# A change to a kernel

A Trainium2 kernel in raw Bass. Each change is traced through the code before it is run; then its result is given, and at the end why.

## The inputs

From the reference program:

~~~python
D_MODEL = 1024
BATCH = 1
SEQ = 256
DEPTH = 2
N_MIXERS = 2
PLE_DIM = 256
FFN_HIDDEN = ((8 * D_MODEL // 3 + 255) // 256) * 256
DA_HEADS = 8
DA_HEAD_DIM = D_MODEL // (2 * DA_HEADS)
Q_BLOCK = 128
NA_HEADS = 16
NA_HEAD_DIM = D_MODEL // NA_HEADS
GRID_W = 64
NA_KR = 8
NA_KC = 16
NORM_EPS = 1e-6
SUBLN_EPS = 1e-5
DEPTH_2 = 1
N_META = 16
D_MIX = D_MODEL
HEAD_DIM = 64
D_ATTN = D_MIX // 2
N_ATTN_HEADS = D_ATTN // HEAD_DIM
D_CONV = D_MIX - D_ATTN
N_CONV_GROUPS = D_CONV // HEAD_DIM
CONV_WIDTH = 3
D_FF = 4 * D_MODEL
EPS = 1e-5
NEG_INF = -1e30
D_IN_PROJ = 3 * D_ATTN + N_ATTN_HEADS + 3 * D_CONV
_drawn_inputs = setup_inputs
def setup_inputs(seed=0):
    out = dict(first_inputs(seed))
    for name, value in second_inputs(seed + 1).items():
        if name != "x":
            out[name + "_2"] = value
    return out
def setup_inputs(seed=0):
    import zlib
    import numpy as np
    out = dict(_drawn_inputs(seed))
    spreads = {}
    factors = {'norm_ple': 4.416,
     'da_lambda_k1': 8.0,
     'da_lambda_q2': 8.0,
     'out_norm_g_2': 3.834,
     'norm_mlp_g_2': 3.586,
     'final_norm_g_2': 2.697}
    for name, (base, spread) in spreads.items():
        noise = np.random.default_rng([zlib.crc32(name.encode()), seed]).standard_normal(out[name].shape)
        drawn = base * np.exp(spread * noise) if base else spread * noise
        out[name] = __import__('jax').numpy.asarray(drawn.astype(out[name].dtype))
    for name, factor in factors.items():
        out[name] = (out[name] * factor).astype(out[name].dtype)
    return out
~~~

## The kernel

This version passes the check below. Parts that the changes do not touch are left out, as marked.

~~~python
import math
from contextlib import ExitStack
import concourse.bass as bass
from concourse import mybir
ALU = mybir.AluOpType
ACT = mybir.ActivationFunctionType
F32 = mybir.dt.float32
F32R = mybir.dt.float32r
I32 = mybir.dt.int32
AX_X = mybir.AxisListType.X
P = 128
D = 1024
S = 256
TB = S // P
META = 16
T = META + S
KD = D // P
X0 = 64
XP = X0 + S
UNIT = 2048
RAW = 4
RING = 4
# ... lines 23 to 34 left out
class Order:
    def __init__(self, sem, keys):
        self.sem = sem
        self.place = {k: n + 1 for n, k in enumerate(keys)}
        assert len(self.place) == len(keys)
    def nth(self, *key):
        return self.place[key]
def two_blocks_kernel(nc, t, out):
    ctx = ExitStack()
    with ctx:
        def sb(name, shape, dt=F32):
            return ctx.enter_context(nc.sbuf_tensor(name, shape, dt))
        def sem(name):
            return ctx.enter_context(nc.semaphore(name))
# ... lines 49 to 62 left out
        PARTS = [("q", 0), ("k", 0), ("v", 0), ("k", 1), ("v", 1), ("q", 2), ("k", 2), ("v", 2), ("q", 3), ("k", 3), ("v", 3)]
# ... lines 64 to 98 left out
        for kh in range(2):
# ... lines 100 to 112 left out
        raw = sb("raw", [P, RAW, UNIT])
        wh = sb("wh", [P, RING, UNIT], F32R)
        wl = sb("wl", [P, RING, UNIT], F32R)
        h = sb("h", [P, TB, D])
        hn = sb("hn", [P, TB, D])
        xh = sb("xh", [P, KD, XP], F32R)
        xl = sb("xl", [P, KD, XP], F32R)
# ... lines 120 to 130 left out
        ident = sb("ident", [P, P])
# ... lines 132 to 148 left out
        gain_cols = sb("gain_cols", [P, KD])
# ... lines 150 to 158 left out
        bank = [ctx.enter_context(nc.psum_tensor(f"bank{i}", [P, 512], F32)) for i in range(8)]
# ... lines 160 to 201 left out
        def tok(b):
            return slice(X0 + b * P, X0 + (b + 1) * P)
        NORMS = ["mix0", "ffn0", "ple0", "mix1", "ffn1", "ple1", "fin1", "mix2", "ffn2", "fin2"]
        BC = [(b, c) for b in range(2) for c in range(2)]
        CB = [(b, c) for c in range(2) for b in range(2)]
        TURNS = []
        for l in range(3):
            TURNS += [(f"mix{l}", *k) for k in CB] + ([("meta", 0, 0)] if l == 0 else [])
            TURNS += [(f"att{l}", b, c) for c in range(2) for b in range(2)]
            TURNS += [(f"ffn{l}", *k) for k in CB]
            if l < 2:
                TURNS += [(f"ple{l}", *k) for k in CB]
        SQ, NRM = [], []
        for n in NORMS:
            if n == "fin1":
                SQ += [(m, b, c) for c in range(2) for m in ("fin1", "mix2") for b in range(2)]
                NRM += [(m, b, c) for c in range(2) for b in range(2) for m in ("fin1", "mix2")]
            elif n != "mix2":
                SQ += [(n, *k) for k in (BC if n == "mix0" else CB)]
                NRM += [(n, *k) for k in (CB if n in LATER else BC)] if n != "mix0" else []
            if n == "mix0":
                SQ.append(("meta", 0, 0))
                NRM.append(("meta", 0, 0))
        ATT = [(l, i) for l in range(3) for i in range(16)]
        ITS = [(l, j, b) for l in range(3) for j in range(ffn_shape[l][0]) for b in range(2)]
        s_raw = [sem(f"raw_landed{i}") for i in range(RAW)]
        s_hi = sem("unit_hi")
        s_lo = sem("unit_lo")
        s_used = sem("unit_used")
        sumsq = Order(sem("sumsq"), SQ)
# ... lines 232 to 239 stand in the diff
        diag_ready = Order(sem("diag_ready"), [("mix0",), ("mix1",), ("mix2",)])
        r_spread = Order(sem("r_spread"), [("mix0",), ("mix1",), ("mix2",)])
        r_ready = Order(sem("r_ready"), [("mix0",), ("mix1",), ("mix2",)])
        k_ready = Order(sem("k_ready"), QUARTERS + [(2, 0), (2, 1)])
        v_ready = Order(sem("v_ready"), QUARTERS + [(2, c) for c in range(3)])
        scored = Order(sem("scored"), ATT)
        shifted = Order(sem("shifted"), ATT)
        exped = Order(sem("exped"), ATT)
        mixed = Order(sem("mixed"), [(0, i) for i in range(16)])
        p_turned = Order(sem("p_turned"), ATT)
        p_copied = Order(sem("p_copied"), ATT)
        valued = Order(sem("valued"), ATT)
        o_out0 = Order(sem("o_out0"), [(0, g) for g in range(4)])
        o_out = Order(sem("o_out"), [(1, g) for g in range(4)] + [(2, g) for g in range(2)])
        head_sq = Order(sem("head_sq"), [(0, 0), (0, 1), (0, 2), (0, 3), (2, 0), (2, 1)])
        heads = Order(sem("heads"), [(0, c, b) for c in range(2) for b in range(2)] + [(2, 0), (2, 1)])
        emb_turned = Order(sem("emb_turned"), [(l,) for l in range(2)])
        emb_hi = Order(sem("emb_hi"), [(l,) for l in range(2)])
        emb_lo = Order(sem("emb_lo"), [(l,) for l in range(2)])
        pp_done = Order(sem("pp_done"), [(l,) for l in range(2)])
        pp_ready = Order(sem("pp_ready"), [(l, b) for l in range(2) for b in range(2)])
# ... lines 261 to 264 left out
        summed = Order(sem("summed"), SUMS)
        gate_e = Order(sem("gate_e"), [(l, n, b) for l in range(2) for n in range(2) for b in range(2)])
# ... lines 267 to 270 left out
        added = Order(sem("added"), RES)
        up_done = Order(sem("up_done"), [(l, j) for l in range(3) for j in range(ffn_shape[l][0])])
        act_e = Order(sem("act_e"), ITS)
        act_a = Order(sem("act_a"), ITS)
        a_turned = Order(sem("a_turned"), ITS)
        a_hi = Order(sem("a_hi"), ITS)
        a_lo = Order(sem("a_lo"), ITS)
# ... lines 278 to 281 left out
        s_x = [sem(f"x_landed{b}") for b in range(TB)]
        s_gain = [sem(f"gain_landed{i}") for i in range(2)]
        s_first = [sem(f"first_unit_landed{k}") for k in range(4)]
        s_gain_first = sem("gain_first_landed")
        s_gturned = sem("gain_first_turned")
        s_gcols = sem("gain_cols_ready")
# ... lines 288 to 308 left out
        s_rkeys = sem("r_keys_ready")
        s_qcopied = sem("q_copied")
        s_kcopied = sem("k_copied")
        s_cdone = sem("c_blocks_done")
        s_udone = sem("u_blocks_done")
        s_bdone = sem("b_first_half_done")
        s_c = sem("c_over_rms")
        s_cu = sem("cu_ready")
        s_y = sem("y_ready")
        s_ysq = sem("y_squared")
        s_ysum = sem("y_squares_summed")
        s_yroot = sem("y_roots_ready")
        s_yspread = sem("y_roots_spread")
        s_ynormed = sem("y_normed")
        s_residual = sem("residual_normed")
        s_store = sem("stored")
        def used(eng, u):
            eng.wait_ge(s_used, u + 1)
        def wait(eng, order, *key):
# ... lines 328 to 333 stand in the diff
            if name in ("att0", "att1") and c == 0:
                return bank[b]
            return bank[6 + b]
        def up_bank(j, b):
            return bank[2 * b] if j == 0 else bank[4 + b]
        def pp_bank(b, n):
            return bank[4 + n] if b == 0 else bank[2 * n]
        SLOTS = 12
        STEPS = [[]] + [[s] for s in range(8)] + [[], [8], [9], [10], [11], [], [], [12], [13]]
        TAIL = 14
        def part_of_slot(slot):
            return PARTS[2 + slot // 2]
        def part_bank(part, c):
            return bank[(PARTS.index((part, c)) + 1) % 4]
        GROUP = (4, 4, 8)
        STEPS_2 = [[], [0], [1, 2]] + [[2 * n - 3, 2 * n - 2] for n in range(3, 11)] + [[]] * 4
        PROB_2 = (0, 256, 640, 896)
        def prob_2(s, n):
            flat = prob[:, :, :].rearrange("p a b -> p (a b)")
# ... lines 353 to 355 left out
        def head_rows(half):
            return slice(64 * half, 64 * half + 64)
# ... lines 358 to 361 left out
        def _(sp):
            for b in range(TB):
                sp.dma_start(h[:, b, :], t["x"][0].rearrange("(b p) n -> p b n", p=P)[:, b, :]).then_inc(s_x[b], 16)
            for i in range(NU):
                if i >= RAW:
                    sp.wait_ge(s_lo, split_count(i - RAW))
                dst = raw[:, i % RAW, :]
                dst = dst.rearrange("p (k n) -> p k n", n=units[i][-1][1])
                if i == 0:
                    for k in range(4):
                        sp.dma_start(dst[:, k, :], units[0][0][2][:, k, :]).then_inc(s_first[k], 16)
                    continue
                for c0, c1, src in units[i]:
                    sp.dma_start(dst[:, :, c0:c1], src).then_inc(s_raw[i % RAW], 16)
# ... lines 376 to 379 left out
        landed = []
        count = [0] * RAW
        for i in range(NU):
            count[i % RAW] += 16 * len(units[i]) if i else 0
            landed.append(count[i % RAW])
        @block.gpsimd
        def _(pool):
# ... lines 387 to 398 left out
            link(nc.gpsimd.memset(ident[:, :], 0.0))
            nc.gpsimd.affine_select(out=ident[:, :], in_=ident[:, :], compare_op=ALU.not_equal, fill=1.0, base=0,
# ... lines 401 to 407 left out
            pool.wait_ge(s_raw[1], landed[1])
# ... lines 409 to 412 left out
            with nc.allow_non_contiguous_dma("biases and convolution weights, a few KB"):
# ... lines 414 to 418 left out
                for at in (0, 64):
                    pool.dma_start(bf[at:at + 8, :], t["b_f_2"].rearrange("a h -> h a")).then_inc(s_small, 16)
# ... lines 421 to 456 left out
            wait(pool, turned, "mix1", 1, 1)
# ... lines 458 to 500 left out
        def _(act):
            own = [0]
            split = [0]
# ... lines 504 to 507 left out
            def split_to(n):
                while split[0] < min(n, NU):
                    i = split[0]
                    act.wait_ge(s_raw[i % RAW], landed[i])
                    if i >= RING:
                        used(act, i - RING)
                    nc.scalar.activation(wh[:, i % RING, :], raw[:, i % RAW, :], ACT.Copy).then_inc(s_hi, 1)
                    split[0] += 1
            def square(name, b, c, junk, src=h):
                i = 4 * NORMS.index(name) + 2 * b + c
                nc.scalar.activation(junk, src[:, b, 512 * c:512 * c + 512], ACT.Square, scale=D ** -0.5,
                                     accum_out=stat[:, i:i + 1]).then_inc(sumsq.sem, 1)
            def squares_and_turns(stage, name, c):
                for b in range(TB):
                    i = 2 * c + b
                    wait(act, added, stage, c, b)
                    square(name, b, c, prob[:, i, :] if i < 3 else pt[:, 0, :])
                    turn_hi(name, b, c)
            def turn_hi(name, b, c):
                wait(act, turned, name, b, c)
                nc.scalar.activation(xh[:, 4 * c:4 * c + 4, tok(b)],
                                     turn_bank(name, b, c)[:, :].rearrange("p (k s) -> p k s", k=4),
                                     ACT.Copy).then_inc(turned_hi.sem, 1)
# ... lines 531 to 561 stand in the diff
                    square("mix0", b, c, hn[:, b, 512 * c:512 * c + 512])
            act.wait_ge(s_meta, 32)
            nc.scalar.activation(meta_n, meta_s, ACT.Square, scale=D ** -0.5,
                                 accum_out=stat[0:META, 40:41]).then_inc(sumsq.sem, 1)
            split_to(4)
            wait(act, turned, "meta", 0, 0)
            nc.scalar.activation(xh[:, :, X0 - META:X0], bank[6][:, 0:P].rearrange("p (k s) -> p k s", k=KD),
                                 ACT.Copy).then_inc(turned_hi.sem, 1)
            act.wait_ge(s_lamr, 1)
            nc.scalar.activation(lam[:, 2:4], lam[:, 0:2], ACT.Exp).then_inc(s_lamr, 1)
            def exponentials(l, s):
                if s >= 16:
                    return
                g, b = s // 2, s % 2
                wait(act, shifted, l, s)
                if l < 2:
                    for m in range(2):
                        ins = nc.scalar.activation(prob[:, s % 3, 256 * m:256 * m + 256], prob[:, s % 3, 256 * m:256 * m + 256],
                                                   ACT.Exp, scale=-1.0, bias=row_neg[:, s % 3, m:m + 1],
                                                   accum_out=row_sum[:, b, 2 * g + m:2 * g + m + 1])
                    ins.then_inc(exped.sem, 1)
                else:
                    n = META + P * (b + 1)
                    nc.scalar.activation(prob_2(s, n), prob_2(s, n), ACT.Exp, scale=-1.0,
                                         bias=row_neg[:, s % 4, 0:1],
                                         accum_out=row_sum[:, b, g:g + 1]).then_inc(exped.sem, 1)
            def copy_turned(l, i):
# ... lines 589 to 594 left out
                nc.scalar.activation(pt[:, i % 2, 0:n], bank[6][:, 0:n], ACT.Copy).then_inc(p_copied.sem, 1)
            def attention_step(l, s):
# ... lines 597 to 603 left out
                if l == 0 and 0 <= e < 16 and e % 4 == 3:
                    g = e // 4
                    wait(act, valued, 0, e)
                    nc.scalar.activation(hn[:, :, 256 * g:256 * g + 256],
                                         bank[7][:, :].rearrange("p (b n) -> p b n", b=TB), ACT.Copy).then_inc(o_out0.sem, 1)
# ... lines 609 to 613 left out
                    for b in range(TB):
                        for m in range(2):
                            at, col = P * (2 * b + m), 4 * b + 2 * (g % 2) + m
                            ins = nc.scalar.activation(p_in[:, at:at + P], hn[:, b, P * (2 * g + m):P * (2 * g + m + 1)],
                                                       ACT.Square, accum_out=hst_m[:, 8 * (g // 2) + col:8 * (g // 2) + col + 1])
                    ins.then_inc(head_sq.sem, 1)
            def spread_root(name, src):
                wait(act, r_spread, name)
                nc.scalar.activation(r_cols[:, META:T], src[:, 0:S], ACT.Copy).then_inc(r_ready.sem, 1)
            def feed_forward(l):
                n_it, kt, dn = ffn_shape[l]
                name = f"ffn{l}"
                for j in range(n_it):
# ... lines 627 to 631 left out
                    for b in range(TB):
# ... lines 633 to 638 left out
                        if l < 2:
                            ins = nc.scalar.activation(e_s[:, b, 0:256], up_bank(j, b)[:, 0:256], ACT.Tanh,
                                                       scale=r_half[:, LATER.index(name), b:b + 1])
# ... lines 642 to 645 left out
                    for b in range(TB):
                        wait(act, a_turned, l, j, b)
                        nc.scalar.activation(ah[:, 0:256 * kt].rearrange("p (k s) -> p k s", s=S)[:, :, b * P:(b + 1) * P],
                                             bank[6 + b][:, 0:kt * P].rearrange("p (k s) -> p k s", s=P),
                                             ACT.Copy).then_inc(a_hi.sem, 1)
                split_to(first["down", l, n_it - 1] + dn + 3)
            for l in range(LAYERS):
                def q_out(c):
# ... lines 654 to 656 left out
                    for m in range(2 * c, 2 * c + (4 if c == 0 else 2)):
                        ins = nc.scalar.activation(q_t[:, m, :], q_t[:, m, :], ACT.Identity, scale=HEAD_SCALE,
                                                   bias=bias_q8[:, m:m + 1])
                    ins.then_inc(q_ready.sem, 1)
                def v_copy(c):
                    used(act, first["v", 0, c])
                    cols = slice(256 * c, 256 * c + 256)
                    for b in range(TB):
                        ins = nc.scalar.activation(v_s[:, b, cols], part_bank("v", c)[:, S * b:S * b + S], ACT.Copy,
                                                   scale=rstd[:, b:b + 1])
# ... lines 667 to 669 left out
                spread_root(f"mix{l}", bank[4])
# ... lines 671 to 673 left out
                nc.scalar.activation(ah[:, 512:1024], bank[6][:, :], ACT.Copy).then_inc(emb_hi.sem, 1)
# ... lines 675 to 694 left out
                def pp_out(b):
# ... lines 696 to 701 left out
                    for n in range(2):
                        ins = nc.scalar.activation(pp[:, b, 512 * n:512 * n + 512], pp_bank(b, n)[:, :], ACT.Copy, scale=0.5)
# ... lines 704 to 710 left out
                for n in range(2):
                    u = first["gate", l] + 2 * n
                    if n == 1:
                        turns_hi(f"mix{l + 1}", 0)
                    else:
                        split_to(u + 5)
                    for b in range(TB):
# ... lines 718 to 726 left out
                        nc.scalar.activation(prob[:, b, :], bank[2 * b + 1 if n == 0 else 4 + b][:, :], ACT.Tanh,
                                             scale=r_half[:, LATER.index(name), b:b + 1]).then_inc(gate_e.sem, 1)
# ... lines 729 to 733 left out
                    if l == 1:
                        for b in range(TB):
                            wait(act, normed, "fin1", b, n)
                            at = 2 * T + 512 * (2 * n + b)
                            square("mix2", b, n, b_reg[:, at:at + 512], w1)
                turns_hi(f"mix{l + 1}", 1)
# ... lines 740 to 742 left out
            for b in range(TB):
                ins = nc.scalar.activation(h[:, b, :], w1[:, b, :], ACT.Copy, scale=r_one[:, b:b + 1])
# ... lines 745 to 748 left out
            for half in range(2):
                rows = head_rows(half)
                for m in range(2):
                    ins = nc.scalar.activation(qx[rows, 4 * m + half:4 * m + half + 3:2, :],
                                               bank[m][rows, :].rearrange("p (g s) -> p g s", g=2), ACT.Copy, scale=HEAD_SCALE)
# ... lines 754 to 757 left out
            for half in range(2):
                rows = head_rows(half)
                for m in range(4):
                    ins = nc.scalar.activation(kx[rows, 2 * m + half, :], bank[4 + m][rows, 0:T], ACT.Copy)
# ... lines 762 to 764 left out
            nc.scalar.activation(f_e, f_e, ACT.Exp, scale=-1.0).then_inc(s_fe, 1)
# ... lines 766 to 768 left out
            nc.scalar.activation(kx[64:72, 0:8:2, :], f_c[64:72, :].unsqueeze(1).to_broadcast([8, 4, T]),
                                 ACT.Copy).then_inc(s_kcum, 1)
# ... lines 771 to 785 left out
            for i in range(2):
                act.wait_ge(s_ynormed, i + 1)
                nc.scalar.activation(xh[:, 4 + 2 * i:6 + 2 * i, X0:XP], y_s[:, 2 * i:2 * i + 2, :],
                                     ACT.Copy).then_inc(turned_hi.sem, 1)
# ... lines 790 to 796 left out
        def _(pe):
            def unit(u):
                pe.wait_ge(s_lo, split_count(u))
                return wh[:, u % RING, :], wl[:, u % RING, :]
# ... lines 801 to 805 left out
            def x_of(k, cols):
                return xh[:, k, cols], xl[:, k, cols]
            def need(name, b, c):
                wait(pe, turned_lo, name, b, c)
            def turn(name, b, c):
                if c == 1 and name != "mix0" and not name.startswith("att"):
                    need(name, b, 0)
                for k in range(4):
                    ins = nc.tensor.transpose(turn_bank(name, b, c)[:, k * P:(k + 1) * P],
                                              (h if name == "mix0" else hn)[:, b, (4 * c + k) * P:(4 * c + k + 1) * P],
                                              ident[:, :])
                ins.then_inc(turned.sem, 1)
            def norm_turn(name, b, c):
                wait(pe, normed, name, b, c)
                turn(name, b, c)
# ... lines 821 to 823 left out
            def tokens_unit(u, kh, banks, name, first_kh, last_kh, cols=(tok(0), tok(1)), signal=None, fine=False):
                w_hi, w_lo = (w.rearrange("p (k n) -> p k n", k=4) for w in unit(u))
                for b, c in enumerate(cols):
                    if name and b < TB:
                        need(name, b, kh)
# ... lines 829 to 835 left out
                    elif kh == last_kh and signal:
                        ins.then_inc(signal, 1)
                    yield
            def features_unit(u, kh, dst, shared, cols, name, fine=False, free=None, signal=None):
                w_hi, w_lo = (w.rearrange("p (k n) -> p k n", k=4) for w in unit(u))
                for b in range(TB):
                    need(name, b, kh)
                for m in range(4):
                    if free and kh == 0:
                        free(m)
                    cleared = shared and m % 2 == 1
                    for k in range(4):
                        ins = three(dst(m), (w_hi[:, k, m * P:(m + 1) * P], w_lo[:, k, m * P:(m + 1) * P]),
                                    x_of(4 * kh + k, cols), kh == 0 and k == 0 and not cleared,
                                    kh == 1 and k == 3)
                    if m == 3:
                        ins.then_inc(s_used, 1)
                    elif signal and kh == 1:
                        ins.then_inc(signal, 1)
                    if fine or m % 2 == 1:
                        yield
            def first_unit(steps, name, spots):
                for at, _ in enumerate(steps):
                    if at in spots:
                        norm_turn(name, spots.index(at), 1)
# ... lines 861 to 869 stand in the diff
                                        x_of(4 * kh + k, cols), kh == 0 and k == 0 and m % 2 == 0, kh == 1 and k == 3)
                    ins.then_inc(s_used, 1)
            def run(steps):
                for _ in steps:
                    pass
            def spread_root(name, dst):
                wait(pe, diag_ready, name)
                pe.wait_ge(s_ident, 3)
                nc.tensor.matmul(dst[:, 0:S], ones[:, :], diag, start=True, stop=True).then_inc(r_spread.sem, 1)
            def pair(first_bank):
                return lambda m: bank[first_bank + m // 2][:, 256 * (m % 2):256 * (m % 2) + 256]
            def score(l, s):
                if s < 16:
                    g, b = s // 2, s % 2
                    if l < 2:
                        if s >= 1:
                            wait(pe, shifted, l, s - 1)
                        if s % 4 == 0:
                            wait(pe, q_ready, l, s // 4 if s >= 8 else 0)
                            wait(pe, k_ready, l, s // 4)
                        for m in range(2):
                            half = slice(64 * m, 64 * m + 64)
# ... lines 892 to 904 left out
            def apply(l, s):
                i = s - 2
                if 0 <= i < 16:
# ... lines 908 to 915 left out
                    if l < 2:
                        for m in range(1 if l == 0 else 2):
                            for kb in range(2):
                                cols = slice(256 * m + P * kb, 256 * m + P * kb + P)
                                ins = nc.tensor.transpose(dst[:, cols], prob[:, i % 3, cols], ident[:, :])
                    else:
                        for c in range(b + 2):
                            ins = nc.tensor.transpose(dst[:, P * c:P * c + P], prob_2(i, 384)[:, P * c:P * c + P], ident[:, :])
                    ins.then_inc(p_turned.sem, 1)
                i = s - 3
                if 0 <= i < 16:
# ... lines 927 to 939 left out
                    elif l == 1:
# ... lines 941 to 956 left out
            def feed_forward(l):
                n_it, kt, dn = ffn_shape[l]
                name = f"ffn{l}"
                def a_turn(j, b):
# ... lines 961 to 963 left out
                    for k in range(kt):
                        ins = nc.tensor.transpose(bank[6 + b][:, k * P:(k + 1) * P],
                                                  a_s[:, b, k * P:(k + 1) * P], ident[:, :])
# ... lines 967 to 975 left out
                for j in range(1, n_it + 1):
# ... lines 977 to 985 left out
                    for d in range(dn):
# ... lines 987 to 991 left out
                        for at, (b, k, n) in enumerate(parts):
                            if d == 0:
                                wait(pe, a_lo, l, j - 1, b)
                            cols = slice(S * (2 * d + k) + b * P, S * (2 * d + k) + (b + 1) * P)
                            ins = three(bank[2 * b + n][:, :], (ah[:, cols], al[:, cols]),
                                        (w_hi[:, k, 512 * n:512 * n + 512], w_lo[:, k, 512 * n:512 * n + 512]),
                                        j == 1 and d == 0 and k == 0, last and k == 1)
                            if at == 7:
                                ins.then_inc(s_used, 1)
                            elif last and k == 1:
                                ins.then_inc(summed.sem, 1)
                            if j < n_it and d == dn - 1 and at % 4 == 3:
                                a_turn(j, b)
            def meta_turn():
                wait(pe, normed, "meta", 0, 0)
                for k in range(KD):
                    ins = nc.tensor.transpose(bank[6][:, META * k:META * k + META], meta_n[:, k * P:(k + 1) * P],
                                              ident[0:META, 0:META])
                ins.then_inc(turned.sem, 1)
            pe.wait_ge(s_ident, 1)
            for l in range(LAYERS):
                mix = f"mix{l}"
# ... lines 1014 to 1023 stand in the diff
                    dst = part_bank(part, c)
                    at = PARTS.index((part, c))
                    if at >= 3:
                        before, bc = PARTS[max(at - 4, 0)]
                        wait(pe, {"q": q_ready, "k": k_ready, "v": v_ready}[before], l, bc)
                    w_hi, w_lo = (w.rearrange("p (k n) -> p k n", k=KD) for w in unit(u))
                    for i in range(2):
# ... lines 1031 to 1037 stand in the diff
                                ins = three(dst[:, half], (w_hi[:, k, i * P:(i + 1) * P], w_lo[:, k, i * P:(i + 1) * P]),
                                            x_of(k, x_cols), i == 0 and k == 0, k == KD - 1)
                        if i == 1:
                            ins.then_inc(s_used, 1)
                        yield
                u = first["q", l, 0]
                if l == 0:
                    first_pair(x_cols)
                    meta_turn()
                else:
                    first_unit(features_unit(u, 0, pair(0), True, x_cols, mix, fine=True), mix, (1, 2))
                    run(features_unit(u + 1, 1, pair(0), True, x_cols, mix))
                spread_root(mix, bank[4])
                run(quarter("k", 0))
                pe.wait_ge(s_emb, 16 * (l + 1))
                if l == 0:
                    need("meta", 0, 0)
                for b in range(TB):
                    for k in range(2):
                        ins = nc.tensor.transpose(bank[6][:, S * k + b * P:S * k + (b + 1) * P],
                                                  p_s[:, b, k * P:(k + 1) * P], ident[:, :])
                ins.then_inc(emb_turned.sem, 1)
                def head_turns(c):
                    for b in range(TB):
# ... lines 1062 to 1065 left out
                        turn(f"att{l}", b, c)
# ... lines 1067 to 1095 left out
                for b in range(TB):
                    if b == 1:
                        norm_turns(name, 0)
                    for n in range(2):
                        for k in range(2):
                            cols = slice(512 + S * k + b * P, 512 + S * k + (b + 1) * P)
# ... lines 1102 to 1106 left out
                for n in range(2):
                    if n == 1:
                        wait(pe, pp_ready, l, 0)
                    for kh in range(2):
# ... lines 1111 to 1113 left out
                        if n == 1 and kh == 1:
                            next(steps)
                            norm_turns(f"mix{l + 1}", 0)
                        run(steps)
            every, x_cols = slice(X0 - META, XP), slice(X0, XP)
# ... lines 1119 to 1125 left out
            for c, n in enumerate((P, P, META)):
                nc.tensor.matmul(bank[3][0:n, T + c:T + c + 1], r_cols[:, P * c:P * c + n], ident[:, 0:1], start=True, stop=True)
# ... lines 1128 to 1131 left out
            chunks = (slice(X0 - META, X0 - META + P), slice(X0 - META + P, X0 - META + 2 * P), slice(XP - META, XP))
# ... lines 1133 to 1157 left out
            for slot, _ in enumerate(mix_units()):
# ... lines 1159 to 1162 left out
                if slot == 13:
                    for b in range(TB):
                        wait(pe, heads, 2, b)
                        turn("att2", b, 0)
            pe.wait_ge(s_cu, 4)
            for at, _ in enumerate(tokens_unit(first["wo", 2], 0, (bank[0], bank[2]), "att2", 0, 1, fine=True)):
                if at == 5:
# ... lines 1170 to 1176 left out
            for at, _ in enumerate(tokens_unit(first["wo", 2] + 1, 0, (bank[1], bank[3]), "att2", 0, 1, fine=True)):
                if at == 3:
                    pe.wait_ge(s_yroot, 1)
                    need("att2", 1, 0)
                    for i in range(2):
                        for m in (2 * i, 2 * i + 1):
                            for b in range(TB):
                                ins = nc.tensor.transpose(bank[6 + i][:, S * (m % 2) + b * P:S * (m % 2) + (b + 1) * P],
                                                          y_root[:, b, m * P:(m + 1) * P], ident[:, :])
                        ins.then_inc(s_yspread, 1)
            need("att2", 1, 1)
# ... lines 1188 to 1194 left out
        def _(dve):
            own = [0]
            split = [0]
# ... lines 1198 to 1201 left out
            def split_to(n):
                while split[0] < min(n, NU):
                    i = split[0]
                    dve.wait_ge(s_hi, split_count(i))
                    nc.vector.tensor_tensor(wl[:, i % RING, :], raw[:, i % RAW, :],
                                            wh[:, i % RING, :].bitcast(F32), ALU.subtract).then_inc(s_lo, 1)
                    split[0] += 1
# ... lines 1209 to 1231 left out
            def norm(name, b, r_):
# ... lines 1233 to 1235 left out
                for c in range(2):
                    cols = slice(512 * c, 512 * c + 512)
# ... lines 1238 to 1240 left out
            def scale_half(name, b, c, src=h, dst=hn):
# ... lines 1242 to 1244 left out
                cols = slice(512 * c, 512 * c + 512)
# ... lines 1246 to 1253 left out
            def diagonal(name, r_):
                for b in range(TB):
                    ins = nc.vector.tensor_scalar(diag[:, b * P:(b + 1) * P], ident[:, :], r_[:, b:b + 1], None, ALU.mult)
                ins.then_inc(diag_ready.sem, 1)
            def turn_lo(name, b, c):
                wait(dve, turned_hi, name, b, c)
                dst = (slice(None), slice(4 * c, 4 * c + 4), tok(b))
                nc.vector.tensor_tensor(xl[dst], turn_bank(name, b, c)[:, :].rearrange("p (k s) -> p k s", k=4),
                                        xh[dst].bitcast(F32), ALU.subtract).then_inc(turned_lo.sem, 1)
# ... lines 1263 to 1283 left out
            def attention_step(l, s):
                if s < 16:
# ... lines 1286 to 1289 left out
                    if l < 2:
                        for m in range(2):
                            hd = g if l == 0 else 2 * g + m
                            ins = nc.vector.tensor_tensor_reduce(
                                out=prob[:, s % 3, 256 * m:256 * m + 256], in0=bank[4 + m][:, 0:256],
                                in1=near[:, hd, P - P * b:P - P * b + 256], scale=-1.0, scalar=3.0e38,
                                op0=ALU.add, op1=ALU.min, accum_out=row_neg[:, s % 3, m:m + 1])
                        ins.then_inc(shifted.sem, 1)
                    else:
                        n = META + P * (b + 1)
                        nc.vector.tensor_tensor_reduce(
                            out=prob_2(s, n), in0=bank[4 + s % 2][:, 0:n], in1=causal[:, b, 0:n], scale=-1.0,
# ... lines 1302 to 1304 left out
                if l == 0 and 0 <= i < 16:
# ... lines 1306 to 1311 left out
                    nc.vector.scalar_tensor_tensor(out=prob[:, i % 3, 0:256], in0=prob[:, i % 3, 0:256],
                                                   scalar=r_[:, 0:1], in1=prob[:, i % 3, 256:512],
                                                   op0=ALU.mult, op1=ALU.subtract).then_inc(mixed.sem, 1)
# ... lines 1315 to 1332 left out
            def head_norms(c):
                if c == 0:
                    dve.wait_ge(s_small, 16 * 9)
                for b in range(TB):
                    for m in range(4):
                        dst = hn[:, b, 512 * c + P * m:512 * c + P * (m + 1)]
                        at = 8 * c + 4 * b + m
                        ins = nc.vector.scalar_tensor_tensor(out=dst, in0=dst, scalar=hst[:, at:at + 1],
                                                             in1=sub_gain[:, :], op0=ALU.mult, op1=ALU.mult)
                    ins.then_inc(heads.sem, 1)
            def head_sums(g):
                wait(dve, head_sq, 2, g)
                for b in range(TB):
                    at = 8 * b + 4 * g
                    ins = nc.vector.tensor_reduce(hst_m[:, at:at + 4],
# ... lines 1348 to 1372 left out
            def feed_forward(l):
# ... lines 1374 to 1376 left out
                for j in range(n_it):
# ... lines 1378 to 1388 left out
                                                           scalar=r_sq[:, i_, b:b + 1], in1=up_bank(j, b)[:, 256:512],
                                                           op0=ALU.mult, op1=ALU.mult).then_inc(act_a.sem, 1)
                        else:
                            nc.vector.scalar_tensor_tensor(out=a_s[:, b, :], in0=e_s[:, b, :],
                                                           scalar=r_sq[:, i_, b:b + 1], in1=up_bank(j, b)[:, :],
                                                           op0=ALU.mult, op1=ALU.mult).then_inc(act_a.sem, 1)
                    split_to(u + 2 + (dn if j else 0) + 3)
                    for b in range(TB):
                        wait(dve, a_hi, l, j, b)
                        v = (slice(None), slice(None), slice(b * P, (b + 1) * P))
                        nc.vector.tensor_tensor(al[:, 0:256 * kt].rearrange("p (k s) -> p k s", s=S)[v],
                                                bank[6 + b][:, 0:kt * P].rearrange("p (k s) -> p k s", s=P),
                                                ah[:, 0:256 * kt].bitcast(F32).rearrange("p (k s) -> p k s", s=S)[v],
                                                ALU.subtract).then_inc(a_lo.sem, 1)
                u = first["down", l, n_it - 1] + dn
                split_to(u + 3)
                def done(n, b):
                    if (n, b) == (1, 1):
                        used(dve, u - 1)
# ... lines 1408 to 1436 stand in the diff
            dve.wait_ge(s_meta, 32)
            link(nc.vector.tensor_scalar(stat[0:META, 40:41], stat[0:META, 40:41], EPS_2, None, ALU.add))
            inv_root(rstd[0:META, 20:21], stat[0:META, 40:41])
            nc.vector.scalar_tensor_tensor(out=meta_n, in0=meta_s, scalar=rstd[0:META, 20:21], in1=meta_gain,
                                           op0=ALU.mult, op1=ALU.mult).then_inc(normed.sem, 1)
            split_to(4)
            wait(dve, turned_hi, "meta", 0, 0)
            nc.vector.tensor_tensor(xl[:, :, X0 - META:X0], bank[6][:, 0:P].rearrange("p (k s) -> p k s", k=KD),
                                    xh[:, :, X0 - META:X0].bitcast(F32), ALU.subtract).then_inc(turned_lo.sem, 1)
            dve.wait_ge(s_lamv, 64)
            for m in range(2):
                ins = nc.vector.tensor_tensor_reduce(out=lam_out, in0=lams[:, 2 * m, :], in1=lams[:, 2 * m + 1, :],
                                                     scale=1.0, scalar=0.0, op0=ALU.mult, op1=ALU.add,
                                                     accum_out=lam[:, m:m + 1])
                if m == 0:
                    link(ins)
            ins.then_inc(s_lamr, 1)
            dve.wait_ge(s_dist, 1)
# ... lines 1455 to 1461 left out
            nc.vector.tensor_scalar(lam[:, 0:1], lam[:, 2:3], lam[:, 3:4], LAM_INIT, ALU.subtract, ALU.add).then_inc(s_lamr, 1)
            dve.wait_ge(s_lamr, 3)
            for l in range(LAYERS):
# ... lines 1465 to 1467 left out
                def q_over_rms(c):
                    used(dve, first["q", l, c] + (1 if c == 0 else 0))
                    wait(dve, r_ready, f"mix{l}")
# ... lines 1471 to 1490 left out
                def v_out(c):
# ... lines 1492 to 1494 left out
                    cols = slice(256 * c, 256 * c + 256)
                    src = part_bank("v", c)[:, :].rearrange("p (b n) -> p b n", b=TB)
                    dve.wait_ge(s_bv, 16)
                    for b in range(TB):
                        at = 2 * NORMS.index("mix1") + b
                        ins = nc.vector.scalar_tensor_tensor(out=v_s[:, b, cols], in0=src[:, b, :], scalar=rstd[:, at:at + 1],
# ... lines 1501 to 1508 left out
                nc.vector.tensor_tensor(al[:, 512:1024], bank[6][:, :], ah[:, 512:1024].bitcast(F32),
                                        ALU.subtract).then_inc(emb_lo.sem, 1)
# ... lines 1511 to 1542 left out
                for n in range(2):
                    if n == 1:
                        split_to(first["gate", l] + 6)
                        turns_lo(f"mix{l + 1}", 0)
# ... lines 1547 to 1566 left out
                turns_lo(f"mix{l + 1}", 1)
# ... lines 1568 to 1587 left out
            nc.vector.tensor_tensor(wf_out_l, wf_twice, wf_out.bitcast(F32), ALU.subtract).then_inc(s_wf, 1)
# ... lines 1589 to 1601 left out
            link(nc.vector.scalar_tensor_tensor(out=f_z, in0=f_z, scalar=0.0, in1=f_e, op0=ALU.min, op1=ALU.subtract))
# ... lines 1603 to 1606 left out
            def v_chunk(c):
# ... lines 1608 to 1611 left out
                rows = slice(0, META if c == 2 else P)
# ... lines 1613 to 1680 left out
            for i in range(2):
                wait(dve, turned_hi, "att2", i, 1)
                dst = (slice(None), slice(4 + 2 * i, 6 + 2 * i), slice(X0, XP))
                nc.vector.tensor_tensor(xl[dst], y_s[:, 2 * i:2 * i + 2, :], xh[dst].bitcast(F32),
                                        ALU.subtract).then_inc(turned_lo.sem, 1)
# ... lines 1686 to 1692 left out
LATER = ["ffn0", "ple0", "mix1", "ffn1", "ple1", "ffn2"]
# ... lines 1694 to 1708 left out
~~~

## The check

Each version is built for the chip and then run in the instruction-level simulator with its race detector on. The run must end, and the outputs must be finite and agree with the reference within bounds. A version can fail by a data race, a semaphore race, a deadlock, NaN or inf, wrong values, a read of memory that it has not written, or a refusal by the build. The simulator fills memory that was never written with NaN and refuses most reads of bytes that still belong to an earlier tile.

## Change 1, to the kernel above

~~~diff
--- before.py
+++ after.py
@@ -232,8 +232,12 @@
         normed = Order(sem("normed"), NRM)
         rooted = Order(sem("rooted"), [(n,) for n in LATER if n != "mix1"])
         turned = Order(sem("turned"), [k for k in TURNS if (k[0], k[2]) != ("att2", 1)])
-        turned_hi = Order(sem("turned_hi"), TURNS)
-        turned_lo = Order(sem("turned_lo"), TURNS)
+        HALVED = [k for k in TURNS if (k[0], k[2]) != ("mix0", 0)]
+        turned_hi = Order(sem("turned_hi"), HALVED)
+        turned_lo = Order(sem("turned_lo"), HALVED)
+        FIRST = [(k, 0) for k in range(4)] + [(k, 1) for k in range(4)]
+        first_hi = Order(sem("first_blocks_hi"), FIRST)
+        first_lo = Order(sem("first_blocks_lo"), FIRST)
         QUARTERS = [(l, c) for l in range(2) for c in range(4)]
         q_ready = Order(sem("q_ready"), [(l, c) for l in range(2) for c in (0, 2, 3)])
         q_scaled = Order(sem("q_scaled"), [(1, 0), (1, 2), (1, 3), (2, 0), (2, 1)])
@@ -328,6 +332,9 @@
             eng.wait_ge(order.sem, order.nth(*key))
         def split_count(u):
             return 4 * (u + 1) if u < 2 else u + 7
+        def first_bank(b, k):
+            at = 6 if b == 0 else (7, 2, 3, 3)[k]
+            return bank[at][:, k * P:(k + 1) * P]
         def turn_bank(name, b, c):
             if (name, c) == ("mix0", 1):
                 return bank[4 + b]
@@ -531,31 +538,39 @@
             def turns_hi(name, c):
                 for b in range(TB):
                     turn_hi(name, b, c)
+            def gained_hi(b, c, k):
+                return nc.scalar.activation(xh[:, 4 * c + k, tok(b)], first_bank(b, k) if c == 0 else
+                                            turn_bank("mix0", b, c)[:, k * P:(k + 1) * P], ACT.Copy,
+                                            scale=gain_cols[:, 4 * c + k:4 * c + k + 1])
             def first_turn_hi(b, c):
                 wait(act, turned, "mix0", b, c)
                 for k in range(4):
-                    ins = nc.scalar.activation(xh[:, 4 * c + k, tok(b)], turn_bank("mix0", b, c)[:, k * P:(k + 1) * P], ACT.Copy,
-                                               scale=gain_cols[:, 4 * c + k:4 * c + k + 1])
+                    ins = gained_hi(b, c, k)
                 ins.then_inc(turned_hi.sem, 1)
-            def split_blocks(u):
-                for k in range(4):
-                    if u == 0:
-                        act.wait_ge(s_first[k], 16)
-                    elif k == 0:
-                        act.wait_ge(s_raw[u], landed[u])
-                    nc.scalar.activation(wh[:, u, 512 * k:512 * k + 512], raw[:, u, 512 * k:512 * k + 512],
-                                         ACT.Copy).then_inc(s_hi, 1)
-                split[0] = u + 1
+            def split_block(u, k):
+                nc.scalar.activation(wh[:, u, 512 * k:512 * k + 512], raw[:, u, 512 * k:512 * k + 512],
+                                     ACT.Copy).then_inc(s_hi, 1)
             act.dma_start(gain_rows[:, :], t["norm_mix"][0].rearrange("(k p) -> k p", p=P)).then_inc(s_gain_first, 16)
             act.wait_ge(s_gturned, 1)
             nc.scalar.activation(gain_cols[:, :], bank[3][:, 0:KD], ACT.Copy).then_inc(s_gcols, 1)
             act.wait_ge(s_gcols, 1)
-            for b in range(TB):
-                first_turn_hi(b, 0)
-            split_blocks(0)
+            wait(act, turned, "mix0", 0, 0)
+            for k in range(4):
+                gained_hi(0, 0, k).then_inc(first_hi.sem, 1)
+            wait(act, turned, "mix0", 1, 0)
+            for k in range(4):
+                gained_hi(1, 0, k).then_inc(first_hi.sem, 1)
+                if k == 2:
+                    continue
+                for at in (2, 3) if k == 3 else (k,):
+                    act.wait_ge(s_first[at], 16)
+                    split_block(0, at)
             for b in range(TB):
                 first_turn_hi(b, 1)
-            split_blocks(1)
+            act.wait_ge(s_raw[1], landed[1])
+            for k in range(4):
+                split_block(1, k)
+            split[0] = 2
             split_to(3)
             for b in range(TB):
                 for c in range(2):
@@ -861,9 +876,12 @@
             def first_pair(cols):
                 for kh in range(2):
                     w_hi, w_lo = (w[:, kh, :].rearrange("p (k n) -> p k n", k=4) for w in (wh, wl))
-                    for b in range(TB):
-                        need("mix0", b, kh)
                     for k in range(4):
+                        for b in range(TB):
+                            if kh == 0:
+                                wait(pe, first_lo, k, b)
+                            elif k == 0:
+                                need("mix0", b, 1)
                         pe.wait_ge(s_lo, 4 * kh + k + 1)
                         for m in range(4):
                             ins = three(pair(0)(m), (w_hi[:, k, m * P:(m + 1) * P], w_lo[:, k, m * P:(m + 1) * P]),
@@ -1014,10 +1032,15 @@
                 if l == 0:
                     pe.wait_ge(s_gain_first, 16)
                     nc.tensor.transpose(bank[3][:, 0:KD], gain_rows[:, :], ident[0:KD, 0:KD]).then_inc(s_gturned, 1)
-                    for c in range(2):
-                        for b in range(TB):
-                            pe.wait_ge(s_x[b], 16)
-                            turn(mix, b, c)
+                    for b in range(TB):
+                        pe.wait_ge(s_x[b], 16)
+                        if b == 1:
+                            pe.wait_ge(s_gcols, 1)
+                        for k in range(4):
+                            ins = nc.tensor.transpose(first_bank(b, k), h[:, b, k * P:(k + 1) * P], ident[:, :])
+                        ins.then_inc(turned.sem, 1)
+                    for b in range(TB):
+                        turn(mix, b, 1)
                 x_cols = slice(X0, XP)
                 def quarter(part, c):
                     u = first[part, l, c]
@@ -1031,7 +1054,8 @@
                         half = slice(S * i, S * i + S)
                         for k in range(KD):
                             if part == "v":
-                                need(mix, i, k // 4)
+                                if (l, k // 4) != (0, 0):
+                                    need(mix, i, k // 4)
                                 ins = three(dst[:, half], x_of(k, tok(i)), (w_hi[:, k, :], w_lo[:, k, :]),
                                             i == 0 and k == 0, k == KD - 1)
                             else:
@@ -1408,29 +1432,36 @@
                     else:
                         wait(dve, summed, f"dn{l}", n, b)
                 add_scale(f"dn{l}", f"ple{l}" if l < 2 else None, done)
+            def gained_lo(b, c, k):
+                at = 4 * c + k
+                return nc.vector.scalar_tensor_tensor(out=xl[:, at, tok(b)],
+                                                      in0=first_bank(b, k) if c == 0 else
+                                                      turn_bank("mix0", b, c)[:, k * P:(k + 1) * P],
+                                                      scalar=gain_cols[:, at:at + 1], in1=xh[:, at, tok(b)].bitcast(F32),
+                                                      op0=ALU.mult, op1=ALU.subtract)
             def first_turn_lo(b, c):
                 wait(dve, turned_hi, "mix0", b, c)
                 for k in range(4):
-                    at = 4 * c + k
-                    ins = nc.vector.scalar_tensor_tensor(out=xl[:, at, tok(b)],
-                                                         in0=turn_bank("mix0", b, c)[:, k * P:(k + 1) * P],
-                                                         scalar=gain_cols[:, at:at + 1], in1=xh[:, at, tok(b)].bitcast(F32),
-                                                         op0=ALU.mult, op1=ALU.subtract)
+                    ins = gained_lo(b, c, k)
                 ins.then_inc(turned_lo.sem, 1)
-            def split_blocks(u):
-                for k in range(4):
-                    at = slice(512 * k, 512 * k + 512)
-                    dve.wait_ge(s_hi, 4 * u + k + 1)
-                    nc.vector.tensor_tensor(wl[:, u, at], raw[:, u, at], wh[:, u, at].bitcast(F32),
-                                            ALU.subtract).then_inc(s_lo, 1)
-                split[0] = u + 1
+            def split_block(u, k):
+                at = slice(512 * k, 512 * k + 512)
+                dve.wait_ge(s_hi, 4 * u + k + 1)
+                nc.vector.tensor_tensor(wl[:, u, at], raw[:, u, at], wh[:, u, at].bitcast(F32),
+                                        ALU.subtract).then_inc(s_lo, 1)
             dve.wait_ge(s_gcols, 1)
-            for b in range(TB):
-                first_turn_lo(b, 0)
-            split_blocks(0)
+            wait(dve, first_hi, 3, 0)
+            for k in range(4):
+                gained_lo(0, 0, k).then_inc(first_lo.sem, 1)
+            for k in range(4):
+                wait(dve, first_hi, k if k < 2 else 3, 1)
+                gained_lo(1, 0, k).then_inc(first_lo.sem, 1)
+                split_block(0, k)
             for b in range(TB):
                 first_turn_lo(b, 1)
-            split_blocks(1)
+            for k in range(4):
+                split_block(1, k)
+            split[0] = 2
             split_to(3)
             diagonal("mix0", row_roots("mix0", EPS))
             wait(dve, sumsq, "meta", 0, 0)
~~~

### Trace

1. Hunks in the diff's order.
   - Orders: `turned_hi` and `turned_lo` lose the keys ("mix0", b, 0). New `first_hi` and `first_lo` have 8 keys each, (k,0) at 1..4 and (k,1) at 5..8.
   - `first_bank`: b=0 uses bank 6. b=1 uses banks 7, 2, 3, 3 for k=0..3, at columns 128k.
   - ACT: `gained_hi` and `split_block`. The mix0 c=0 blocks increment `first_hi` one at a time, and unit 0 weight blocks are mixed in among the b=1 blocks.
   - PE `first_pair`: per-k waits on `first_lo`; `need("mix0", b, 1)` for kh=1.
   - PE start: c=0 transposes go to `first_bank`, with a wait on `s_gcols` before b=1.
   - PE `quarter`: the v part skips `need` for l=0, k<4.
   - DVE: `gained_lo` and `split_block`, interleaved too, with one weight block after each b=1 block.

2. Semaphore positions. TURNS begins with mix0 (0,0),(1,0),(0,1),(1,1), then meta. `turned` keeps all of these at 1..5. PE increments it after the b=0 blocks, after the b=1 blocks, after `turn(mix, 0, 1)`, after `turn(mix, 1, 1)`, then in `meta_turn`, which matches. HALVED gives (mix0,0,1)=1, (mix0,1,1)=2, meta=3. ACT increments `turned_hi` in `first_turn_hi(0,1)`, `first_turn_hi(1,1)` and the meta copy, giving 1, 2, 3. DVE does the same for `turned_lo`. Later keys shift down by two on both the waiting and the incrementing side, since every printed wait goes through `nth`.

3. Does any lookup of a removed key remain? Candidates are `first_pair` (now `first_lo` for kh=0), `quarter` v (guarded by `(l, k // 4) != (0, 0)`), `features_unit` (called with mix only in the l>0 branch) and `first_turn_hi/lo` (c=1 only). No printed line asks for ("mix0", b, 0) in the shortened orders. The left-out stretches of layer 0 cannot be checked.

4. PE start and bank 3. PE transposes gain rows into `bank[3][:, 0:KD]` and increments `s_gturned`. ACT copies it to `gain_cols` and increments `s_gcols` on completion. Could PE write bank 3 during that copy? The b=0 blocks go to bank 6. Before b=1, `pe.wait_ge(s_gcols, 1)` holds PE, so banks 7, 2, 3 are written after ACT has finished. ACT's wait for `s_gturned` needs only the earlier PE transpose, so there is no cycle. Blocks 2 and 3 use columns 256:384 and 384:512 of bank 3, with no overlap. These transposes do not accumulate, and the Trainium skill says clearing bits leaves data alone, so packed transposes in one bank keep each other's values.

5. ACT against DVE in PSUM. The Trainium skill's PSUM page makes a collision of two engines in one bank and quadrant, two reads included.
   - b=0, bank 6: ACT reads it four times and reaches first_hi=4. DVE waits `first_hi, 3, 0` = 4 before its first read. ACT then moves to bank 7.
   - b=1, k=0: DVE waits for 5, at which point ACT is done with bank 7 and may be in bank 2.
   - k=1: DVE waits for 6, and ACT is done with bank 2 and may be in bank 3.
   - k=2: blocks 2 and 3 share bank 3. Waiting for first_hi=7 would collide with ACT's k=3 read. The line is `wait(dve, first_hi, k if k < 2 else 3, 1)`, which gives 8. ACT is then past bank 3.
   - k=3: 8 again. ACT's next PSUM reads are banks 4 and 5, while DVE waits for turned_hi 1 and 2 there.
   In bank 4, ACT finishes `first_turn_hi(0,1)` before DVE enters. Bank 5 is entered after turned_hi=2. These close.

6. PE against readers. While ACT reads bank 6, PE may be writing 7, 2, 3. ACT's b=1 reads wait for turned=2, set by the last of four transposes. PE then writes banks 4 and 5, which ACT reads only after turned=3 and 4. DVE's reads come after ACT's increments, so they inherit these. All banks differ.

7. Weight blocks. ACT for b=1: k=0 makes first_hi 5, waits s_first[0], then s_hi=1. k=1 makes first_hi 6, then s_hi=2. k=2 makes first_hi 7 and continues. k=3 makes first_hi 8, then blocks 2 and 3, s_hi=3 and 4. The `for at in (2, 3) if k == 3 else (k,)` expression parses as a choice between two tuples. DVE waits s_hi 1, 2, 3, 4 and produces s_lo 1..4. Unit 1 gives 5..8 on each, after ACT's `act.wait_ge(s_raw[1], landed[1])`. `split[0] = 2` on both engines, so `split_to(3)` handles unit 2 with s_hi=9 = split_count(2), and DVE waits for 9. SP reuses raw slot 0 at s_lo≥4, which still means unit 0 is subtracted.

8. Can the interleaving deadlock? DVE at k=2 needs first_hi=8. ACT reaches it after waits on s_first[0] and s_first[1], both plain DMAs, and on turned=2. ACT has no wait on DVE in this stretch. PE waits on DVE only in `first_pair`, after issuing all mix0 turns. No cycle appears.

9. `first_pair` data. For k it reads `xh[:, k, X0:XP]` and xl, both token halves. It waits for first_lo k+1 and 5+k. At k=0 these are 1 and 5; at k=1, 2 and 6; at k=3, 4 and 8. DVE's first_lo order is b=0 k=0..3, then b=1 k=0..3, so position 5+k does mean block (k,1). The xh half is covered because DVE had waited for the matching first_hi. Weights wait for s_lo k+1. For kh=1 the wait is `need("mix0", b, 1)` at k=0, values 1 and 2, and s_lo 5..8. The start flags are unchanged.

10. Next writers of the newly used banks. `quarter("k", 0)` goes to `bank[(1+1)%4]` = bank 2. v 0 goes to bank 3. Neither has a release wait, as at<3. Is DVE's read of banks 2 and 3 finished? PE has already passed first_lo=8 in `first_pair`, and it follows DVE's last read and, through first_hi=8, ACT's. Both quarters begin with start=True, so stale bits do not matter. Bank 6 in `meta_turn` also follows first_lo=8. `spread_root` in bank 4 follows turned_lo=1 and 2. Bank 7's next use is later on PE.

11. The removed `need` in v at l=0: x_of(k, tok(i)) for k<4 was published by first_lo=8, already passed by the same PE queue. k≥4 still waits turned_lo.

12. Same-engine reads: `gain_cols` is written by ACT and read by ACT after its own `s_gcols` wait, and DVE waits as well. `gained_lo` has one PSUM tensor input, one SBUF input and a [P,1] scalar, a legal mix. Two semaphores are added; the total cannot be formed from the printed lines.

13. Weighing. The riskiest access is DVE's read of bank 3 block 2 while ACT could be on block 3; the wait for first_hi=8 closes it. The second is PE's early write of bank 3, closed by the `s_gcols` wait. No fault was found, so the forecast is a pass, with the remaining doubt in left-out lines.

Verdict before the run: it passes the check (chance of passing: 93 in 100).

### Result

The version passed the check.

## Why change 1 passed

A near version failed with a data race:

~~~text
PsumBankConflict: PSUM bank conflict (core 0): DVE READ(bank6) and the earlier Activation READ(bank6) both use PSUM bank 6, partitions 0-31, and nothing orders them: the earlier instruction is Activation instruction #6 and engine DVE is only synchronized with Activation instructions through #3.
Prior Instruction I-696 : ACT Activation out=[dt.float32r@xh_set+1024:[[2560, 128], [1, 128]]] in=[dt.float32@bank6_set+384:[[512, 128], [1, 128]], 0, dt.float32@gain_cols_set+3:[[8, 128], [1, 1]], 0] func=ActivationFunctionType.Copy  update:S[first_blocks_hi]++1
[cut]
~~~

From that version to this one:

~~~diff
--- before.py
+++ after.py
@@ -333,4 +333,7 @@
         def split_count(u):
             return 4 * (u + 1) if u < 2 else u + 7
+        def first_bank(b, k):
+            at = 6 if b == 0 else (7, 2, 3, 3)[k]
+            return bank[at][:, k * P:(k + 1) * P]
         def turn_bank(name, b, c):
             if (name, c) == ("mix0", 1):
@@ -537,5 +540,6 @@
                     turn_hi(name, b, c)
             def gained_hi(b, c, k):
-                return nc.scalar.activation(xh[:, 4 * c + k, tok(b)], turn_bank("mix0", b, c)[:, k * P:(k + 1) * P], ACT.Copy,
+                return nc.scalar.activation(xh[:, 4 * c + k, tok(b)], first_bank(b, k) if c == 0 else
+                                            turn_bank("mix0", b, c)[:, k * P:(k + 1) * P], ACT.Copy,
                                             scale=gain_cols[:, 4 * c + k:4 * c + k + 1])
             def first_turn_hi(b, c):
@@ -557,6 +561,9 @@
             for k in range(4):
                 gained_hi(1, 0, k).then_inc(first_hi.sem, 1)
-                act.wait_ge(s_first[k], 16)
-                split_block(0, k)
+                if k == 2:
+                    continue
+                for at in (2, 3) if k == 3 else (k,):
+                    act.wait_ge(s_first[at], 16)
+                    split_block(0, at)
             for b in range(TB):
                 first_turn_hi(b, 1)
@@ -1026,8 +1033,13 @@
                     pe.wait_ge(s_gain_first, 16)
                     nc.tensor.transpose(bank[3][:, 0:KD], gain_rows[:, :], ident[0:KD, 0:KD]).then_inc(s_gturned, 1)
-                    for c in range(2):
-                        for b in range(TB):
-                            pe.wait_ge(s_x[b], 16)
-                            turn(mix, b, c)
+                    for b in range(TB):
+                        pe.wait_ge(s_x[b], 16)
+                        if b == 1:
+                            pe.wait_ge(s_gcols, 1)
+                        for k in range(4):
+                            ins = nc.tensor.transpose(first_bank(b, k), h[:, b, k * P:(k + 1) * P], ident[:, :])
+                        ins.then_inc(turned.sem, 1)
+                    for b in range(TB):
+                        turn(mix, b, 1)
                 x_cols = slice(X0, XP)
                 def quarter(part, c):
@@ -1424,5 +1436,6 @@
                 at = 4 * c + k
                 return nc.vector.scalar_tensor_tensor(out=xl[:, at, tok(b)],
-                                                      in0=turn_bank("mix0", b, c)[:, k * P:(k + 1) * P],
+                                                      in0=first_bank(b, k) if c == 0 else
+                                                      turn_bank("mix0", b, c)[:, k * P:(k + 1) * P],
                                                       scalar=gain_cols[:, at:at + 1], in1=xh[:, at, tok(b)].bitcast(F32),
                                                       op0=ALU.mult, op1=ALU.subtract)
@@ -1438,9 +1451,9 @@
                                         ALU.subtract).then_inc(s_lo, 1)
             dve.wait_ge(s_gcols, 1)
+            wait(dve, first_hi, 3, 0)
             for k in range(4):
-                wait(dve, first_hi, k, 0)
                 gained_lo(0, 0, k).then_inc(first_lo.sem, 1)
             for k in range(4):
-                wait(dve, first_hi, k, 1)
+                wait(dve, first_hi, k if k < 2 else 3, 1)
                 gained_lo(1, 0, k).then_inc(first_lo.sem, 1)
                 split_block(0, k)
~~~

The deciding rule is in the Trainium skill's PSUM page and in the message: two engines may not access one PSUM bank and quadrant together, even when both only read.

In the near version DVE entered block 0 after `wait(dve, first_hi, k, 0)` with k=0. All four b=0 blocks sit in bank 6. The message names the ACT read at `bank6_set+384` with `gain_cols_set+3`, which is block k=3. It says DVE is synchronized only through Activation #3, while that read is #6. The numbering fits #3 being block 0, so the DVE read is likely `gained_lo(0, 0, 0)`.

Here `wait(dve, first_hi, 3, 0)` asks for 4, after ACT's last read of the b=0 blocks in bank 6. ACT then moves to bank 7.

For b=1 the near version kept all blocks in bank 7 behind per-block waits, open to the same conflict (not run). `first_bank` spreads them over 7, 2, 3, 3, and `k if k < 2 else 3` makes DVE wait for 8 before the shared bank 3. Bank 3 also held the gain transpose. PE's `pe.wait_ge(s_gcols, 1)` keeps its b=1 writes behind ACT's copy of it.

On a chip. No chip run of this version is shown, and a pass in the simulator leaves that open.

The trace in hindsight. The forecast was right. Step 5 decided it: it counts bank 6 (4 before DVE's first read), banks 7 and 2 (5 and 6) and the shared bank 3 (8), on the rule that reads collide too. Step 4 closes the early reuse of bank 3 by `s_gcols`, and steps 9 and 10 close the operands and the next writers through first_lo=8. The pass settles, for the simulator, the doubts in steps 3 and 12 about left-out lookups of removed keys and the semaphore total; both had rested on lines not printed, as did step 10's remark on bank 7's next use.

To carry over. When a hand-over between ACT and DVE is split from one signal per PSUM bank into one per block, check which blocks share a bank and quadrant: the second reader must be ordered with the first engine's reads of all of them, as here by a wait for the last read of that bank, not only with the read of its own block.
